# A change to a kernel

A Trainium2 kernel in Tile. Each change is traced through the code before it is run; then its result is given, and at the end why.

## The inputs

From the reference program:

~~~python
D_MODEL = 1024
BATCH = 1
SEQ = 512
DEPTH = 2
HEAD_DIM = 64
CONV_CH = D_MODEL // 4
CONV_WIDTH = 31
ATT_WIDTH = 3 * D_MODEL // 8
N_ATT_HEADS = ATT_WIDTH // HEAD_DIM
DILATION_PAIRS = ((128, 1), (512, 4), (2048, 16))
ATT_BLOCK = 128
ALIBI_MAX_EXP = 8.0
MASK_VALUE = -1e30
REC_WIDTH = 3 * D_MODEL // 8
REC_KEY_DIM = 64
REC_VAL_DIM = 64
N_REC_HEADS = REC_WIDTH // REC_VAL_DIM
REC_KEY_WIDTH = N_REC_HEADS * REC_KEY_DIM
REC_CHUNK = 64
F_TINY = 1e-30
MIX_WIDTH = CONV_CH + ATT_WIDTH + REC_WIDTH
IN_SPLITS = (CONV_CH, CONV_CH, ATT_WIDTH, ATT_WIDTH, ATT_WIDTH,
             REC_KEY_WIDTH, REC_KEY_WIDTH, REC_KEY_WIDTH, REC_WIDTH, REC_WIDTH)
IN_COLS = sum(IN_SPLITS)
D_FF = ((8 * D_MODEL // 3 + 127) // 128) * 128
FFN_CONV_WIDTH = 3
N_MOD = 6
EPS = 1e-6
CHUNK = 64
Q_BLOCK = 128
ATT_HEADS = 8
ATT_HEAD_DIM = 64
IDX_HEADS = 8
IDX_DIM = 64
TOPK_MAX = 256
ROPE_THETA = 500000.0
ROPE_FRACTION_DIV = 4
GLA_HEADS = 4
GLA_DK = 128
GLA_DV = 256
GLA_TAU = 16.0
def setup_inputs(seed=0):
    out = dict(first_inputs(seed))
    for name, value in second_inputs(seed + 1).items():
        if name != "x":
            out[name + "_2"] = value
    return out
def setup_inputs(seed=0):
    import zlib
    import numpy as np
    out = dict(_drawn_inputs(seed))
    spreads = {}
    factors = {'norm1_w': 3.302,
     'conv_a_b': 8.0,
     'ln_a_w': 6.109,
     'ln_a_b': 8.0,
     'lb_gamma': 4.219,
     'rec_norm_w': 5.41,
     'gla_w_gate_2': 2.768,
     'gla_b_gate_2': 6.17,
     'gla_norm_g_2': 8.0,
     'b_mix_out_2': 2.726,
     'conv_b_2': 5.939,
     'norm2_w': 2.877}
    for name, (base, spread) in spreads.items():
        noise = np.random.default_rng([zlib.crc32(name.encode()), seed]).standard_normal(out[name].shape)
        drawn = base * np.exp(spread * noise) if base else spread * noise
        out[name] = __import__('jax').numpy.asarray(drawn.astype(out[name].dtype))
    for name, factor in factors.items():
        out[name] = (out[name] * factor).astype(out[name].dtype)
    return out
~~~

## The kernel

This version passes the check below. Parts that the changes do not touch are left out, as marked.

~~~python
import itertools
import math
from contextlib import ExitStack, contextmanager
import numpy as np
import concourse.bass as bass
import concourse.tile as tile
from concourse import mybir
F32 = mybir.dt.float32
F32R = mybir.dt.float32r
I32 = mybir.dt.int32
U8 = mybir.dt.uint8
AF = mybir.ActivationFunctionType
OP = mybir.AluOpType
PSUM = bass.MemoryType.PSUM
D = 1024
S = 512
NT = 8
EPS = 1e-6
LN_EPS = 1e-5
FF = 2816
NF = FF // 128
ALPHA = 4.0 ** 0.25
SLOPES = [float(np.float32(2.0 ** (-8.0 * i / 6))) for i in range(1, 7)]
OPEN = (4, 7, 8, 0, 2, 1, 3, 16)
FILL = (100, 115)
LAG = 2
OPEN_TAGS = "ppppssto"
TURN = ("ot", "pp")
TURN_AT = 3
CONV = (0, 210)
LEVELS = (1, 2, 4, 8, 16, 32, 64)
NEG = -1e30
ROPE_LAG = 10
IQ, GQ, AQ, AK, GR, GB, GA = 1, 5, 9, 13, 17, 25, 33
FIRST_UP = (0, NF, 1)
MIX2 = (40, 16, 8, 40, 38, 40, 96)
BANKS = {"p": 4, "s": 2, "t": 1, "o": 1}
LNEXP = "natural_log_exp_and_others"
HALF = (slice(0, 256), slice(256, 512))
FULL = slice(0, 512)
def _cols(v):
    v = np.asarray(v)
    return np.ascontiguousarray(v.reshape(-1, 128).T)
def _pack_cm(w):
    K, C = w.shape
    return w.reshape(K // 128, 128, C // 128, 128).transpose(2, 1, 0, 3)
def _pack_tm(w):
    C = w.shape[1]
    return w.reshape(2, 4, 128, C // 256, 256).transpose(3, 0, 2, 1, 4)
# ... lines 50 to 53 left out
def _offsets(spec):
    out, at = {}, 0
    for n, w in spec:
        out[n] = (at, at + w)
        at += w
    return out, at
OFF1, NV1 = _offsets(VEC1)
OFF2, NV2 = _offsets(VEC2)
INV = (1.0, 0.1939227432012558, 0.03760603070259094, 0.007292664609849453, 0.0014142135623842478,
       0.00027424818836152554, 5.3182957344688475e-05, 1.0313385246263351e-05)
def _constants():
# ... lines 65 to 70 left out
    m = np.zeros((128, 7, 128), np.float32)
    for i, n in enumerate(LEVELS):
        b = p // n
        m[:, i] = (b[:, None] // 2 == b[None, :] // 2) & (b[:, None] != b[None, :])
# ... lines 75 to 89 left out
def host_inputs(inp):
# ... lines 91 to 114 left out
    for l in range(2):
        for n, _ in VEC1:
# ... lines 117 to 121 left out
            elif n == "lb_gamma":
                t = lbg.reshape(2, 2, 6, 64).transpose(1, 3, 0, 2).reshape(128, 12)
            else:
                t = _cols(np.asarray(inp[n])[l])
            v[l, :, o0:o1] = t
# ... lines 127 to 149 left out
    for l in range(2):
        for n, _ in VEC2:
            o0, o1 = OFF2[n]
            src = np.asarray(inp[n + "_2"])[l]
            v[l, :, o0:o1] = (src.T.reshape(44, 128, 3).transpose(1, 0, 2).reshape(128, 132) if n == "conv_w"
                              else _cols(src))
    a["vec2"] = v
    a.update(_constants())
    return {k: np.ascontiguousarray(t) for k, t in a.items()}
def drain(g):
    while True:
        try:
            next(g)
        except StopIteration as e:
            return e.value
def weave(*threads):
    live = [[0.0, i, g, n] for i, (g, n) in enumerate(threads)]
    while live:
        t = min(live)
        try:
            t[0] += next(t[2]) / t[3]
        except StopIteration:
            live.remove(t)
def part(g, n):
    yield from itertools.islice(g, n)
def ready_when(cond, cost):
    while not cond():
        yield cost
def delay(g, n, cost):
    for _ in range(n):
        yield cost
    return (yield from g)
def alternate(a, b, cost):
    live = [a, b]
    while live:
        for g in list(live):
            try:
                next(g)
            except StopIteration:
                live.remove(g)
            yield cost
def late(g, n, f):
    yield from itertools.islice(g, n)
    f()
    return (yield from g)
class Net:
    def __init__(self, tc, I, out, es):
        self.tc, self.nc, self.I, self.out = tc, tc.nc, I, out
        self.n = 0
        self.other = self.pinned = self.unpin = None
        self.ntmp, self.kbufs, self.qbufs, self.vbufs, self.nv = 4, 2, 2, 2, 3
        self.pending = []
        self.gate = None
        nc = self.nc
        pool = lambda name, **k: es.enter_context(tc.tile_pool(name=name, bufs=1, **k))
        self.cp = pool("const")
        self.wp = pool("wts")
        self.hp = pool("hid")
        self.ps = pool("psum", space=PSUM)
        self.xd = es.enter_context(tc.tile_pool(name="xd", bufs=1, space=bass.MemoryType.DRAM))
        self.ident = self.one(self.cp, [128, 128], "ident")
        self.bones = self.one(self.cp, [128, 128], "bones")
        self.ones = self.one(self.cp, [128, 128], "ones")
        nc.vector.memset(self.ones, 1.0)
    def tile(self, pool, shape, tag, bufs, dt=F32):
        self.n += 1
        return pool.tile(shape, dt, name=f"{tag}_{self.n}", tag=tag, bufs=bufs)
    def one(self, pool, shape, name, dt=F32):
        return pool.tile(shape, dt, name=name, tag=name, bufs=1)
    def soon(self, n, f):
        self.pending.append([n, f])
    def tick(self, n=1):
        for p in self.pending:
            p[0] -= n
        due = [p for p in self.pending if p[0] <= 0]
        self.pending = [p for p in self.pending if p[0] > 0]
        for _, f in due:
            f()
    def bank(self, tag="p", shape=None):
        return self.tile(self.ps, shape or [128, S], tag, BANKS[tag])
    def load_x(self, src):
        self.xp = self.tc.alloc_tile_pool(name="x", bufs=1, side="right", reuse_waits="tile")
        self.x = [self.one(self.xp, [128, S], f"x{k}") for k in range(NT)]
        for k in range(NT):
            self.nc.sync.dma_start(self.x[k], src(k))
    def drop_x(self):
        self.xp.release()
    def store_x(self):
        self.n += 1
        d = self.xd.tile([128, NT, S], F32, name=f"xd{self.n}", tag="xd", bufs=1)
        for k in range(NT):
            self.nc.sync.dma_start(d[:, k], self.x[k])
        return lambda k: d[:, k]
    def split(self, H, L, src, eng=None):
        self.nc.scalar.copy(H, src)
        (eng or self.nc.vector).tensor_sub(L, src, H.bitcast(F32))
    def weights(self, src, pool=None):
# ... lines 247 to 249 left out
        for i in range(0, n, step):
            c = min(step, n - i)
            raw = self.tile(self.wp, [128, step, m], "wraw", 4)
            self.nc.sync.dma_start(raw[:, :c], src[:, i:i + c])
            H = self.tile(pool or self.wp, [128, step, m], "wH", 4 if pool else 6, F32R)
            L = self.tile(pool or self.wp, [128, step, m], "wL", 4 if pool else 6, F32R)
            self.split(H[:, :c], L[:, :c], raw[:, :c], self.nc.gpsimd)
            out += [(H[:, j], L[:, j]) for j in range(c)]
        return out
    def mm3(self, out, a, b, start, stop, **kw):
        mm = self.nc.tensor.matmul
        self.product = first = mm(out, a[0], b[0], start=start, stop=False, **kw)
        mm(out, a[0], b[1], start=False, stop=False, **kw)
        mm(out, a[1], b[0], start=False, stop=stop, **kw)
        return first
    def dense(self, src, xs, order=None):
        return drain(self.dense_steps(src, xs, order))
    def dense_tm(self, src, xs):
        return drain(self.dense_tm_steps(src, xs))
    def dense_steps(self, src, xs, order=None):
        order = order or range(len(xs))
        p = self.bank()
        K = len(xs)
        for k0 in range(0, K, 8):
            k1 = min(K, k0 + 8)
            w = self.weights(src[:, k0:k1])
            for i in range(k0, k1):
                k = order[i]
                self.mm3(p, w[k - k0], xs[k], i == 0, i == K - 1)
                self.tick()
                yield 0.65
        return p
    def tm_step(self, p, t, k, w, xs):
        x = xs[k]
        tk = slice(t * 128, t * 128 + 128)
        ins = self.mm3(p[t // 2][:, t % 2], (x[0][:, tk], x[1][:, tk]), w, k == 0 and t % 2 == 0, k == 7,
                       skip_group_check=True)
        if k == 0:
            if t % 2:
                self.after(ins, self.opened)
            self.opened = ins
    def dense_tm_steps(self, src, xs):
        p = [self.bank(shape=[128, 2, 256]) for _ in range(2)]
        for c in range(2):
            w = self.weights(src[c])
            for t in range(4):
                for j in range(4):
                    self.tm_step(p, t, 4 * c + j, w[j], xs)
                self.tick(2)
                yield 1.3
        return [p[t // 2][:, t % 2] for t in range(4)]
    def turn(self, P, srcs, xs, order, norm, starts={}):
        K = len(xs)
        order = order or range(K)
        starts, keys = list(starts.values()), list(starts)
        first = [self.weights(s, P) for s in starts[:2]]
        last = [self.weights(s) for s in srcs.values()]
        first += [self.weights(s) for s in starts[2:]]
        for a, sl in enumerate(HALF):
            for i, (ct, w) in enumerate(zip(srcs, last)):
                p = self.bank(TURN[a][i], [128, 256])
                for n, k in enumerate(order):
                    self.mm3(p, w[k], (xs[k][0][:, sl], xs[k][1][:, sl]), n == 0, n == K - 1)
                    if a == 1 and i == 0 and n == 6:
                        norm.begin(0)
# ... lines 315 to 317 left out
        ps = [self.bank() for _ in starts]
        for a, sl in enumerate(HALF):
            for k in range(8):
                if a == 0 and k == TURN_AT:
# ... lines 322 to 328 left out
    def after(self, ins, first):
        self.tc.add_manual_dep(getattr(ins, "ins", ins), getattr(first, "ins", first).name,
                               mybir.DependencyInfo(mybir.DependencyClass.NoSync, mybir.DependencyReason.DATA),
                               reason="bank opened")
    def behind(self, ins):
        if self.gate is not None:
            self.after(ins, self.gate)
    def hidden(self):
        return (self.tile(self.hp, [128, S], "hH", 8, F32R), self.tile(self.hp, [128, S], "hL", 8, F32R))
    def epst(self, v):
        name = f"eps{v}"
        if name not in self.__dict__:
            t = self.one(self.cp, [128, 1], name)
            self.nc.vector.memset(t, v)
            self.__dict__[name] = t
        return self.__dict__[name]
    def table(self, ins):
        self.other = ins
    def lnexp(self):
        self.pinned = self.nc.scalar.preload_act_table_set(LNEXP)
        if self.other is not None:
            self.after(self.pinned, self.other)
    def sigmoid(self, out, src, **kw):
        ins = self.nc.scalar.activation(out, src, AF.Sigmoid, **kw)
        if self.unpin is not None:
            self.after(ins, self.unpin)
            self.unpin = None
        self.table(ins)
    def act(self, out, src, func, **kw):
        ins = self.nc.scalar.activation(out, src, func, **kw)
        if self.pinned is not None:
            self.after(ins, self.pinned)
        self.unpin = ins
    def rsqrt(self, pool, tag, bufs, p, eps, scale, shape=None):
        r = self.tile(pool, shape or list(p.shape), tag, bufs)
        self.act(r, p, AF.Ln, bias=self.epst(eps)[:p.shape[0]], scale=scale)
        self.act(r, r, AF.Exp, scale=-0.5)
        return r
class RmsNorm:
    def __init__(self, N, P, update, w, sh):
        self.N, self.P, self.update, self.w, self.sh = N, P, update, w, sh
        self.acc = N.tile(P, [128, S], "y", 4)
        self.hs, self.r = [], None
    def take(self, k, p, sl):
        N, nc = self.N, self.N.nc
        self.update(k, p, sl)
        if k == 0:
            nc.scalar.square(self.acc[:, sl], N.x[k][:, sl])
        else:
            q = N.tile(self.P, [128, S], "y", 4)
            nc.scalar.square(q[:, sl], N.x[k][:, sl])
            nc.vector.tensor_add(self.acc[:, sl], self.acc[:, sl], q[:, sl])
    def begin(self, a):
        N = self.N
        p = N.bank("s", [128, 256])
        N.nc.tensor.matmul(p, N.ones, self.acc[:, HALF[a]], start=True, stop=True)
        self.r = N.rsqrt(self.P, "rs", 2, p, EPS, 1.0 / D)
    def emit(self, a, ks):
        N, nc, sl = self.N, self.N.nc, HALF[a]
        for k in ks:
            if a == 0:
                self.hs.append(N.hidden())
            H, L = (t[:, sl] for t in self.hs[k])
            x, w = N.x[k][:, sl], self.w[:, k:k + 1]
            if self.sh is None:
                nc.vector.scalar_tensor_tensor(x, x, w, self.r, op0=OP.mult, op1=OP.mult)
                N.split(H, L, x)
            else:
                sh = self.sh[:, k:k + 1]
                t = N.tile(self.P, [128, S], "y", 4)[:, :256]
# ... lines 399 to 401 left out
def silu_c(N, P, pool):
# ... lines 403 to 409 left out
    for i in range(2):
        p = N.bank("o")
        nc.tensor.matmul(p, N.ones[0:1], row[:, S * i:S * i + S], start=True, stop=True)
        nc.scalar.copy(c[:, S * i:S * i + S], p)
    return c
def ada(N, l, c, mod, vec, order, pool, bufs):
    nc = N.nc
    for j in order:
        yield
        w = N.tile(pool, [128, D], "ada", bufs)
        nc.sync.dma_start(w, N.I["w_ada"][l, j])
        ins = nc.vector.scalar_tensor_tensor(w, w, 1.0, c, op0=OP.mult, op1=OP.mult, accum_out=mod[:, j:j + 1])
        if bufs == 1:
            N.after(ins, N.product)
        nc.vector.tensor_add(mod[:, j:j + 1], mod[:, j:j + 1], vec[:, j:j + 1])
def gated(N, mod, vec, which, name):
    nc = N.nc
    sh, sc = (0, 8) if which == 1 else (24, 32)
    o = OFF1[name][0]
    w = N.one(N.cp, [128, 8], f"gw{which}")
    nc.vector.scalar_tensor_tensor(w, mod[:, sc:sc + 8], 1.0, vec[:, o:o + 8], op0=OP.add, op1=OP.mult)
    return w, mod[:, sh:sh + 8]
def conv_pad(N, P, pv, pg):
    nc = N.nc
    g = N.tile(P, [128, S], "tmp", N.ntmp)
    N.sigmoid(g, pg)
    pad = N.tile(P, [128, S + 30], "pad", 2)
    nc.gpsimd.memset(pad[:, :15], 0.0)
    nc.gpsimd.memset(pad[:, S + 15:], 0.0)
    nc.vector.tensor_mul(pad[:, 15:S + 15], pv, g)
    return pad
def conv_taps(N, P, vec, pads, ys, i):
    nc = N.nc
    pad = pads[i]
    y = N.tile(P, [128, S], "cv", 2)
    w0, b0 = OFF1["conv_a_w"][0] + 31 * i, OFF1["conv_a_b"][0] + i
    nc.scalar.activation(y, pad[:, :S], AF.Identity, scale=vec[:, w0:w0 + 1], bias=vec[:, b0:b0 + 1])
    for j in range(1, 31):
        yield 1
        w = vec[:, w0 + j:w0 + j + 1]
        nc.vector.scalar_tensor_tensor(y, pad[:, j:j + S], w, y, op0=OP.mult, op1=OP.add)
    ys[i] = y
def conv_norm(N, P, vec, ys):
# ... lines 453 to 456 left out
        nc.tensor.matmul(p, N.ones, ys[i], start=i == 0, stop=i == 1)
    sq = []
    for i in range(2):
        nc.vector.scalar_tensor_tensor(ys[i], p, -1.0 / 256, ys[i], op0=OP.mult, op1=OP.add)
        q = N.tile(P, [128, S], "tmp", N.ntmp)
# ... lines 462 to 465 left out
    for i in range(2):
        nc.tensor.matmul(p, N.ones, sq[i], start=i == 0, stop=i == 1)
    r = N.rsqrt(P, "tmp", N.ntmp, p, EPS, 1.0 / 256)
    w0, b0 = OFF1["ln_a_w"][0], OFF1["ln_a_b"][0]
    for i in range(2):
# ... lines 471 to 473 left out
def conv_silu(N, P, ys):
    for i in range(2):
        g = N.tile(P, [128, S], "tmp", N.ntmp)
        N.sigmoid(g, ys[i])
        N.nc.vector.tensor_mul(ys[i], ys[i], g)
def values(N, P, ps, vt, g):
    v = N.tile(P, [128, 4, 256], "V", N.nv)
    for t in range(4):
        N.nc.scalar.copy(v[:, t], ps[t])
    vt[g] = v
def head_values(N, P, vt, h):
    nc = N.nc
    g, i = divmod(h, 4)
    v = N.tile(P, [128, 4, 128], "VJ", N.vbufs, F32R)
    src = vt[g][:, :, 64 * i:64 * i + 64]
    nc.scalar.copy(v[:, :, :64], src)
    nc.gpsimd.tensor_sub(v[:, :, 64:], src, v[:, :, :64].bitcast(F32))
    return v
def weighted_values(N, P, v, SH, SL, dst, n=4):
    nc = N.nc
    o = N.bank("o", [128, 256])
    for i in range(n):
        nc.tensor.matmul(o, v[:, i], SH[:, i], start=i == 0, stop=False)
        nc.tensor.matmul(o, v[:, i], SL[:, i], start=False, stop=i == n - 1)
    lo = N.tile(P, [64, 256], "lo", 2)
    nc.scalar.copy(lo, o[64:128])
    nc.vector.tensor_add(dst, o[:64], lo)
def weight_tiles(N, P):
    return [N.tile(P, [128, 4, 256], "W", 6, F32R) for _ in range(2)]
class Recurrence:
    def __init__(self, N, P, vec, l, sib):
        self.N, self.P, self.vec = N, P, vec
        self.sib = sib
        nc = N.nc
        o = OFF1["lb_gamma"][0]
        g0, g1 = vec[:, o:o + 6], vec[:, o + 6:o + 12]
        lb = N.one(P, [128, 6], "lb")
        oml = N.one(P, [128, 6], "oml")
        if l == 0:
            nc.vector.memset(lb, 0.0)
        else:
            m = N.one(P, [128, 6], "lbm")
            e0 = N.one(P, [128, 6], "lbe0")
            nc.vector.tensor_max(m, g0, g1)
            nc.vector.tensor_sub(e0, g0, m)
            nc.vector.tensor_sub(lb, g1, m)
            N.act(e0, e0, AF.Exp)
            N.act(lb, lb, AF.Exp)
            nc.vector.tensor_add(e0, e0, lb)
            nc.vector.reciprocal(e0, e0)
            nc.vector.tensor_mul(lb, lb, e0)
        nc.vector.tensor_scalar(oml, lb, -1.0, 1.0, op0=OP.mult, op1=OP.add)
        self.lb, self.oml = lb, oml
        self.q = {}
    def queries(self, p, j):
        N, P, nc = self.N, self.P, self.N.nc
        g = N.tile(P, [128, S], "tmp", N.ntmp)
        N.sigmoid(g, p)
        for h in range(2):
            q = N.tile(P, [128, S], "rq", 2)
            r = slice(64 * h, 64 * h + 64)
            for d in range(2):
                nc.vector.tensor_mul(q[64 * d:64 * d + 64], p[r], g[r])
            self.q[2 * j + h] = q
    def gates(self, p, h):
        N, P, nc = self.N, self.P, self.N.nc
        F = N.tile(P, [128, S], "rF", 3)
        K = N.tile(P, [128, S], "rK", 4)
        N.sigmoid(F, p)
        N.sigmoid(K, p, scale=-1.0)
        nc.vector.tensor_scalar(F, F, self.oml[:, h:h + 1], self.lb[:, h:h + 1], op0=OP.mult, op1=OP.add)
        nc.vector.tensor_scalar(F, F, 1e-30, None, op0=OP.max)
        nc.vector.tensor_scalar(K, K, self.oml[:, h:h + 1], None, op0=OP.mult)
        return F, K
    def start(self, h, F, K):
        N, P, nc = self.N, self.P, self.N.nc
        f, b = slice(0, 64), slice(64, 128)
        q = self.q.pop(h)
        A = N.tile(P, [128, S], "qs", N.qbufs)
        B = N.tile(P, [128, S], "ks", N.kbufs)
        nc.vector.tensor_mul(A[f], q[f], F[f])
        nc.vector.tensor_mul(B[b], q[b], F[b])
        nc.scalar.copy(A[b], K[b])
        nc.scalar.copy(B[f], K[f])
        acc = N.tile(P, [128, 4, 128], "kl", N.kbufs)
        p = N.bank("s")
        for i in range(4):
            t = slice(128 * i, 128 * i + 128)
            nc.tensor.matmul(p[:, t], K[:, t], q[:, t], start=True, stop=True)
        nc.scalar.copy(acc, p.rearrange("p (b t) -> p b t", b=4))
        T = [F]
        for n in LEVELS:
            t = N.tile(P, [128, S // (2 * n)], f"rT{n}", 2)
# ... lines 567 to 570 left out
    def level(self, lev, A, B, K, acc, T):
        N, P, nc = self.N, self.P, self.N.nc
# ... lines 573 to 575 left out
        R = N.tile(P, [128, S], "rR", 2)
        nc.gpsimd.memset(R, 0.0)
        nc.scalar.copy(v(R, f, 1), v(A, f, 1))
        nc.scalar.copy(v(R, b, 0), v(B, b, 0))
        yield 1
        p = N.bank("s")
        for i in range(4):
            t = slice(128 * i, 128 * i + 128)
            nc.tensor.matmul(p[:, t], K[:, t], R[:, t], start=True, stop=True)
        p = p.rearrange("p (b t) -> p b t", b=4)
        if n < 64:
            nc.vector.copy_predicated(acc, self.sib[:, lev, None, :].to_broadcast([128, 4, 128]), p)
        else:
            nc.scalar.copy(acc[f, :, 64:], p[f, :, 64:])
            nc.scalar.copy(acc[b, :, :64], p[b, :, :64])
        self.grow(lev, A, B, T)
        if n < 64:
            nc.scalar.copy(v(K, f, 0), v(B, f, 0))
            nc.scalar.copy(v(K, b, 1), v(A, b, 1))
    def grow(self, lev, A, B, T):
        nc = self.N.nc
        n = (LEVELS + (128,))[lev]
        v = lambda t, c: t.rearrange("p (m c n) -> p m c n", c=2, n=n)[:, :, c]
        tt = lambda c: T[lev].rearrange("p (m c) -> p m c", c=2)[:, :, c, None].to_broadcast([128, S // (2 * n), n])
        nc.vector.tensor_mul(v(A, 1), v(A, 1), tt(0))
        nc.gpsimd.tensor_mul(v(B, 0), v(B, 0), tt(1))
    def cross(self, A, B, K, acc, T):
        N, P, nc = self.N, self.P, self.N.nc
        mm = nc.tensor.matmul
        f, b = slice(0, 64), slice(64, 128)
        blk = [slice(128 * i, 128 * i + 128) for i in range(4)]
        cr = [N.bank("s", [128, 2, 128]) for _ in range(2)]
        for c, r, k, q in ((0, f, B, A), (1, b, A, B)):
            for h in range(2):
                i = 2 * h + c
                mm(cr[c][:, h], k[r, blk[i]], q[r, blk[i ^ 1]], start=True, stop=True)
        W = [weight_tiles(N, P)]
        def near(h):
            SH, SL = W[h]
            for c in range(2):
                i = 2 * h + c
                N.split(SH[:, i, blk[c]], SL[:, i, blk[c]], acc[:, i])
                N.split(SH[:, i, blk[1 - c]], SL[:, i, blk[1 - c]], cr[c][:, h])
        near(0)
        W.append(weight_tiles(N, P))
        near(1)
        self.grow(7, A, B, T)
        for h, r, k, q in ((0, b, A, B), (1, f, B, A)):
            p = N.bank("s", [128, 2, 256])
            k0 = 2 * (1 - h)
            for i in range(2):
                mm(p[:, i], k[r, blk[k0 + i]], q[r, 256 * h:256 * h + 256], start=True, stop=True)
            SH, SL = W[h]
            N.split(SH[:, k0:k0 + 2], SL[:, k0:k0 + 2], p)
            yield SH, SL
    def head(self, h, FK, vt, o):
        N, P = self.N, self.P
        yield from ready_when(lambda: h in FK, 1)
        x = self.start(h, *FK.pop(h))
        yield 1
        for lev in range(len(LEVELS)):
            yield from self.level(lev, *x)
            yield 1
        yield from ready_when(lambda: h // 4 in vt, 1)
        v = head_values(N, P, vt, h)
        for a, W in enumerate(self.cross(*x)):
            yield 1
            weighted_values(N, P, v, *W, o[:, 256 * a:256 * a + 256])
            yield 1
    def finish(self, o, pg, mixed):
        N, P, nc = self.N, self.P, self.N.nc
        sq = N.tile(P, [128, S], "tmp", N.ntmp)
        nc.scalar.square(sq, o)
        yield 0.6
        p = N.bank("s")
        nc.tensor.matmul(p, N.bones, sq, start=True, stop=True)
        r = N.rsqrt(P, "tmp", N.ntmp, p, EPS, 1.0 / 64)
        nc.vector.tensor_mul(o, o, r)
        nc.vector.tensor_mul(o, o, pg)
        N.split(*mixed, o)
def q_part(N, P, q, odd, scale):
    nc = N.nc
    r = slice(64, 128) if odd else slice(0, 64)
    o = slice(0, 64) if odd else slice(64, 128)
    qs = N.tile(P, [128, S], "qs", N.qbufs, F32R)
    N.behind(nc.scalar.activation(qs[r], q[r], AF.Copy, scale=scale))
    nc.vector.scalar_tensor_tensor(qs[o], q[r], scale, qs[r].bitcast(F32), op0=OP.mult, op1=OP.subtract)
    return qs, r
def qk_parts(N, P, q, k, kl, odd, scale):
    nc = N.nc
    qs, r = q_part(N, P, q, odd, scale)
    o = slice(0, 64) if odd else slice(64, 128)
    ks = N.tile(P, [128, S], "ks", N.kbufs, F32R)
    N.behind(nc.scalar.copy(ks[r], k[r]))
    N.behind(nc.scalar.copy(ks[o], k[r]))
    nc.vector.tensor_sub(kl[r], k[r], ks[r].bitcast(F32))
    return qs, ks, kl, r
def softmax_rows(N, P, p, bias, w):
    nc = N.nc
    s = N.tile(P, [128, S], "tmp", N.ntmp)[:, :w]
    st = N.tile(P, [128, 3], "st3", 6)
    nc.vector.tensor_tensor_reduce(s, p[:, :w], bias, -1.0, 3e38, op0=OP.add, op1=OP.min, accum_out=st[:, 0:1])
    N.act(s, s, AF.Exp, scale=-1.0, bias=st[:, 0:1], accum_out=st[:, 1:2])
    nc.vector.reciprocal(st[:, 2:3], st[:, 1:2])
    nc.vector.tensor_scalar(s, s, st[:, 2:3], None, op0=OP.mult)
    return s
def transpose_probs(N, s, nk, qt, SH, SL):
    nc = N.nc
    p = N.bank("t", [128, 4, 128])
    for kt in range(nk):
        nc.tensor.transpose(p[:, kt], s[:, 128 * kt:128 * kt + 128], N.ident)
    o = slice(128 * (qt % 2), 128 * (qt % 2) + 128)
    N.split(SH[:, :nk, o], SL[:, :nk, o], p[:, :nk])
def key_parts(N, P):
    return N.tile(P, [128, S], "kl", N.kbufs, F32R)
def attention_head(N, P, q, k, kl, vt, h, out, bias, e, causal):
# ... lines 692 to 695 left out
    for a in range(2):
        W = weight_tiles(N, P)
        nk = 2 + 2 * a if causal else 4
        if causal:
            for y in W:
                nc.gpsimd.memset(y[:, nk - 1, :128].bitcast(F32), 0.0)
        for t in (2 * a, 2 * a + 1):
            tk = slice(128 * t, 128 * t + 128)
            n = t + 1 if causal else 4
            w, wm = 128 * n, max(256, 128 * n)
            p = N.bank("s")
            nc.tensor.matmul(p[:, :wm], qh[:, tk], kh[:, :wm], start=True, stop=False)
            nc.tensor.matmul(p[:, :wm], qh[r, tk], klo[r, :wm], start=False, stop=True)
            s = softmax_rows(N, P, p, bias(t), w)
            yield 1
# ... lines 711 to 715 left out
def dilated_head(N, P, h, q, k, kl, vt, out):
    tab = N.tile(P, [128, 896], "alibi", 2)
    N.nc.sync.dma_start(tab, N.I["alibi"][h])
    return attention_head(N, P, q, k, kl, vt, h + 6, out, lambda t: tab[:, 384 - 128 * t:896 - 128 * t], h % 2, False)
def opening(N, P, c, mod, vec):
    nc, I = N.nc, N.I
    acc = N.tile(P, [128, S], "acc", 1)
    nc.scalar.square(acc, N.x[0])
    N.lnexp()
    for k in range(1, NT):
        q = N.tile(P, [128, S], "sq", 3)
        nc.scalar.square(q, N.x[k])
        nc.vector.tensor_add(acc, acc, q)
    p = N.bank("s")
    nc.tensor.matmul(p, N.ones, acc, start=True, stop=True)
    r = N.rsqrt(P, "rs", 1, p, EPS, 1.0 / D)
    ps = [N.bank(t) for t in OPEN_TAGS]
    steps = ada(N, 0, c, mod, vec, [j for k in range(8) for j in (k, 8 + k)], P, 6)
    next(steps)
    o = OFF1["norm1_w"][0]
    hs = []
    for k in range(NT):
        for _ in range(2):
            next(steps, None)
        W = N.weights(I["w1open"][k])
        w, sh = N.tile(P, [128, 1], "w1", 2), mod[:, k:k + 1]
        nc.vector.scalar_tensor_tensor(w, mod[:, 8 + k:9 + k], 1.0, vec[:, o + k:o + k + 1], op0=OP.add, op1=OP.mult)
        t = N.tile(P, [128, S], "nt", 2)
        nc.vector.scalar_tensor_tensor(t, N.x[k], w, r, op0=OP.mult, op1=OP.mult)
# ... lines 745 to 747 left out
        hs.append(h)
        for i, p in enumerate(ps):
            N.mm3(p, W[i], h, k == 0, k == 7)
    return hs, dict(zip(OPEN, ps))
def block1_layer(N, l, mod, vec, sib, src, step, hs, ready):
    nc, I = N.nc, N.I
    N.drop_x()
    with N.tc.tile_pool(name="mix1", bufs=1, reuse_waits="tile") as P:
        def cm(i, take):
            p = ready.pop(i) if i in ready else (yield from N.dense_steps(I["w1cm"][l, i], hs))
            step(1)
            take(p)
        rec = Recurrence(N, P, vec, l, sib)
        vt, FK, pads, qk = {}, {}, [], {}
        orec = [N.tile(P, [128, S], "orec", 3) for _ in range(3)]
        oatt = [N.tile(P, [128, S], "oatt", 3) for _ in range(3)]
        def gates(j):
            yield from cm(4 + j, lambda p: rec.queries(p, j))
            for h in (2 * j, 2 * j + 1):
                yield from cm(7 + h, lambda p: FK.__setitem__(h, rec.gates(p, h)))
        def vals(g):
            ps = yield from N.dense_tm_steps(I["w1tm"][l, g], hs)
            values(N, P, ps, vt, g)
        def conv_in():
            for i in range(2):
                pv = []
                yield from cm(i, pv.append)
                yield from cm(2 + i, lambda p: pads.append(conv_pad(N, P, pv[0], p)))
        def gate_out():
            for j in range(3):
                def take(p):
                    g = N.tile(P, [128, S], "sg", 3)
                    N.sigmoid(g, p)
                    o = OFF1["rec_norm_w"][0] + j
                    nc.vector.scalar_tensor_tensor(g, p, vec[:, o:o + 1], g, op0=OP.mult, op1=OP.mult)
                    sg.append(g)
                yield from cm(13 + j, take)
        def qk_in(j):
            ts = []
            for base in (16, 19):
                def take(p):
                    t = N.tile(P, [128, S], "qk", 4)
                    nc.scalar.copy(t, p)
                    ts.append(t)
                yield from cm(base + j, take)
            qk[j] = ts
        sg, ys, kls, done = [], [None, None], {}, set()
        mixed, first = [], {}
        order = (5, 6, 7, 0, 1, 2, 3, 4)
        chain = itertools.chain
        def heads(e):
            for j in range(3):
                yield from rec.head(2 * j + e, FK, vt, orec[j][64 * e:64 * e + 64])
            if e == 0:
                N.lnexp()
            for j in range(3):
                yield from ready_when(lambda: j in qk and (2 * j + e + 6) // 4 in vt, 1)
                if j not in kls:
                    kls[j] = key_parts(N, P)
                yield from dilated_head(N, P, 2 * j + e, *qk[j], kls[j], vt, oatt[j][64 * e:64 * e + 64])
                done.add((j, e))
        def conv():
            for i in range(2):
                yield from ready_when(lambda: len(pads) > i, 1)
                yield from conv_taps(N, P, vec, pads, ys, i)
            N.lnexp()
            yield from conv_norm(N, P, vec, ys)
            conv_silu(N, P, ys)
        def finish():
            mixed.extend(N.hidden() for _ in range(8))
            yield 0
            yield from ready_when(lambda: len(sg) == 3, 0.5)
            for i in range(3):
                yield from rec.finish(orec[i], sg[i], mixed[5 + i])
                yield 1
            for i in range(2):
                N.split(*mixed[i], ys[i])
            for j in range(2):
                yield from ready_when(lambda: {(j, 0), (j, 1)} <= done, 0.5)
                N.split(*mixed[2 + j], oatt[j])
        def out(ct):
            first[ct] = yield from N.dense_steps(I["w1out"][l, ct], mixed, order)
        drain(chain(gates(0), vals(0)))
        early = [out(ct) for ct in range(3)]
        fill = chain(conv_in(), gates(1), gates(2), vals(1), gate_out(), qk_in(0), vals(2), qk_in(1), qk_in(2),
# ... lines 833 to 837 left out
    def update(ct, p, sl):
        x = N.x[ct][:, sl]
        nc.vector.scalar_tensor_tensor(x, p, mod[:, 16 + ct:17 + ct], x, op0=OP.mult, op1=OP.add)
    with N.tc.tile_pool(name="turn", bufs=1, reuse_waits="tile") as P:
        N.lnexp()
        norm = RmsNorm(N, P, update, *gated(N, mod, vec, 2, "norm2_w"))
        for ct in range(6):
            if ct < 3:
                drain(early[ct])
            norm.take(ct, first.pop(ct) if ct < 3 else N.dense(I["w1out"][l, ct], mixed, order), FULL)
        ready = N.turn(P, {ct: I["w1out"][l, ct] for ct in (6, 7)}, mixed, order, norm,
                       {i: I["w1up"][l, i] for i in FIRST_UP})
    return norm.hs, ready
def block1_ffn(N, l, mod, vec, step, hs, ready, norm, starts):
    nc, I = N.nc, N.I
    def update(ct, p, sl):
        x = N.x[ct][:, sl]
        nc.vector.scalar_tensor_tensor(x, p, mod[:, 40 + ct:41 + ct], x, op0=OP.mult, op1=OP.add)
    return ffn(N, hs, ready, I["w1up"][l], I["w1dn"][l], vec[:, OFF1["conv_f_w"][0]:OFF1["conv_f_w"][1]],
               (-1, 0, 1), AF.Gelu, None, lambda P: RmsNorm(N, P, update, *norm()), starts, step)
def block1(N, I2):
    nc, I = N.nc, N.I
    with N.tc.tile_pool(name="b1", bufs=1) as B:
# ... lines 861 to 865 left out
        with N.tc.tile_pool(name="open", bufs=1, reuse_waits="tile") as P:
# ... lines 867 to 878 left out
        def steps(g):
            def step(n):
                for _ in range(n):
                    if next(g, 0) is not None:
                        break
            return step
        def tables():
            yield from rope_tables(N, N.tile(B, [128, D], "ada", 1), c, freq)
        src = lambda k: I["x"][:, k]
        work = itertools.chain(ada(N, 0, c, mods[0], vecs[0], range(16, 48), B, 1),
                               ada(N, 1, c, mods[1], vecs[1], range(48), B, 1),
                               [None] * 50, tables())
        step = steps(work)
        for l in range(2):
            hs, ready = block1_layer(N, l, mods[l], vecs[l], sib, src, step, hs, ready)
            if l == 0:
# ... lines 895 to 897 left out
                src = N.store_x()
            else:
                return block1_ffn(N, l, mods[l], vecs[l], step, hs, ready, lambda: (fn, None), I2)
def ffn(N, hs, ready, up, dn, taps, shifts, act, bias, norm, starts, step):
    nc = N.nc
    with N.tc.tile_pool(name="ffn", bufs=1, reuse_waits="tile") as P:
        a = []
        for j in range(NF):
            ys = []
            for s in range(2):
                ct = j + NF * s
                p = ready.pop(ct) if ct in ready else N.dense(up[ct], hs)
                step(1)
                y = N.tile(P, [128, S], "y", 4)
                c = taps[:, 3 * ct:3 * ct + 3]
                mid = shifts.index(0)
                if bias is None:
                    nc.scalar.activation(y, p, AF.Copy, scale=c[:, mid:mid + 1])
                else:
                    nc.scalar.activation(y, p, AF.Identity, scale=c[:, mid:mid + 1], bias=bias[:, ct:ct + 1])
                for i, d in enumerate(shifts):
                    if d < 0:
                        nc.vector.scalar_tensor_tensor(y[:, -d:], p[:, :S + d], c[:, i:i + 1], y[:, -d:],
# ... lines 921 to 927 left out
            H = N.tile(P, [128, S], "aH", NF, F32R)
            L = N.tile(P, [128, S], "aL", NF, F32R)
# ... lines 930 to 937 left out
TWO_PI = 2.0 * math.pi
MAGIC = 12582912.0
def rope_tables(N, tab, tmp, f):
    nc = N.nc
    cs, sn, ang, k = tab[:, :S], tab[:, S:], tmp[:, :S], tmp[:, S:]
    pi = k.bitcast(I32)
    nc.sync.dma_start(pi, N.I["pos"].to_broadcast([128, S]))
# ... lines 945 to 968 left out
    N.tabs = N.xd.tile([128, 2, S], F32, name="tabs", tag="tabs", bufs=1)
    nc.sync.dma_start(N.tabs.rearrange("p a b -> p (a b)"), tab)
class Rope:
    def __init__(self, N, P, tab):
        self.N = N
        self.cs, self.sn = tab[:, 0], tab[:, 1]
        self.ys = [N.one(P, [128, S], f"swap{i}") for i in range(3)]
        for y in self.ys:
            N.nc.gpsimd.memset(y, 0.0)
        self.n = 0
    def begin(self, x):
        y = self.ys[self.n % len(self.ys)]
        self.n += 1
        for e in (0, 64):
            self.N.nc.sync.dma_start(y[e:e + 8], x[e + 8:e + 16])
            self.N.nc.sync.dma_start(y[e + 8:e + 16], x[e:e + 8])
        return lambda: self.end(x, y)
    def end(self, x, y):
        N, nc = self.N, self.N.nc
        for ins in (nc.vector.tensor_mul(x, x, self.cs), nc.vector.tensor_mul(y, y, self.sn)):
            N.after(ins, N.product)
        nc.vector.tensor_add(x, x, y)
def rotated(N, P, src, hs, rope, out, ready=None):
    for j in range(4):
        p = ready.pop(0) if ready else (yield from N.dense_steps(src[j], hs))
        x = N.tile(P, [128, S], "X", 8)
        N.nc.scalar.copy(x, p)
        end = rope.begin(x)
        def finish(end=end, x=x):
            end()
            out.append(x)
        N.soon(ROPE_LAG, finish)
def index_parts(N, P, p, rope):
    nc = N.nc
    mc = N.tile(P, [128, S], "tmp", N.ntmp)
    nc.scalar.copy(mc, p)
    glr = N.tile(P, [96, 2, S], "W", 6, F32R)
    one = N.tile(P, [32, S], "tmp", N.ntmp)
# ... lines 1007 to 1012 left out
    w8 = N.tile(P, [128, 4, 8], "w8", 1)
    nc.vector.tensor_scalar(w8, p[:, :, :8], 8.0 ** -0.5, None, op0=OP.mult)
    end = rope.begin(mc)
    kH = N.tile(P, [128, S], "ks", N.kbufs, F32R)
    kL = N.tile(P, [128, S], "kl", N.kbufs, F32R)
    def keys():
        end()
        for r in (slice(0, 64), slice(64, 128)):
            nc.scalar.copy(kH[r], mc[:64])
            nc.vector.tensor_sub(kL[r], mc[:64], kH[:64].bitcast(F32))
    return glr, w8, kH, kL, keys
def stacked(N, out, src, low):
    nc = N.nc
    for i, l in enumerate((0,) + low):
        o = out[32 * i:32 * i + 32]
        if l:
            nc.vector.tensor_sub(o, src, out[:32].bitcast(F32))
        else:
            nc.scalar.copy(o, src)
def index_scores(N, P, iq, w8, kH, kL, sc):
    nc = N.nc
    for h in range(8):
        yield from ready_when(lambda: len(iq) > h // 2, 1)
        qs, r = q_part(N, P, iq[h // 2], h % 2, 0.125)
        for t in range(1, 4):
# ... lines 1038 to 1042 left out
            y = N.tile(P, [128, S], "tmp", N.ntmp)
# ... lines 1044 to 1053 left out
def top_keys(N, P, sc):
    nc = N.nc
    for t in range(1, 4):
        w = 128 * (t + 1)
        s = sc[t][:, :w]
        for _ in range(16):
            m8 = N.tile(P, [128, 8], "m8", 3)
            nc.vector.max(m8, s)
            nc.vector.match_replace(s, m8, s, -2e30)
            yield t + 1
        nc.vector.tensor_scalar(s, s, -1.5e30, NEG, op0=OP.is_gt, op1=OP.mult)
def sparse_attention(N, P, aq, ak, vt, bias, outs):
    def heads(e):
        for j in range(4):
            if j not in kl:
                kl[j] = key_parts(N, P)
                out[j] = N.tile(P, [128, S], "tmp", N.ntmp)
            yield from attention_head(N, P, aq[j], ak[j], kl[j], vt, 2 * j + e, out[j][64 * e:64 * e + 64],
                                      lambda t: bias[t][:, :128 * t + 128], e, True)
            done.add((j, e))
            if {(j, 0), (j, 1)} <= done:
                outs[j] = (N.tile(P, [128, S], "X", 8, F32R), N.tile(P, [128, S], "X", 8, F32R))
                N.split(*outs[j], out[j], N.nc.gpsimd)
    kl, out, done = {}, {}, set()
    return heads(0), delay(heads(1), 5, 1)
class Gla:
    def __init__(self, N, P, l, tri, chunks, vec):
        self.N, self.P, self.l, self.tri, self.chunks, self.vec = N, P, l, tri, chunks, vec
        self.kd, self.q, self.vt, self.o, self.outs = [], [], [], [], []
    def decays(self, glr):
        N, P, nc = self.N, self.P, self.N.nc
        mm = nc.tensor.matmul
        raw = N.tile(P, [32, S], "tmp", N.ntmp)
# ... lines 1087 to 1091 left out
        for t in range(4):
            p = N.bank("o")
            mm(p, glr[:, 128 * t:128 * t + 128], wg, start=True, stop=True)
            y = N.tile(P, [128, S], "G", 16)
# ... lines 1096 to 1103 left out
        for t in range(4):
            H, L = (N.tile(P, [128, S], "tmp", N.ntmp, F32R) for _ in range(2))
# ... lines 1106 to 1111 left out
            y = N.tile(P, [128, S], "G", 16)
# ... lines 1113 to 1115 left out
        e = N.tile(P, [8, S], "tmp", N.ntmp)
        N.act(e, total, AF.Exp, scale=1.0 / 16)
# ... lines 1118 to 1121 left out
        self.et = N.tile(P, [128, 4, 8], "et", 1)
        nc.scalar.copy(self.et, p)
    def keys(self, hs):
        for g in range(2):
            ps = yield from self.N.dense_tm_steps(self.N.I["w2tm"][self.l, g], hs)
            for t in range(4):
                o = self.kd[t][:, 256 * g:256 * g + 256]
                self.N.nc.vector.tensor_mul(o, o, ps[t])
    def queries(self, hs):
        N = self.N
        for h in range(4):
            p = yield from N.dense_steps(N.I["w2cm"][self.l, GQ + h], hs)
            y = N.tile(self.P, [128, S], "G", 16)
            N.nc.scalar.activation(y, p, AF.Copy, scale=128.0 ** -0.5)
            self.q.append(y)
    def values(self, hs):
        N, P, nc = self.N, self.P, self.N.nc
        for h in range(4):
            ps = yield from N.dense_tm_steps(N.I["w2tm"][self.l, 2 + h], hs)
            v = N.tile(P, [128, 4, 256], "V", N.nv)
            m = N.tile(P, [128, 4], "vm", 2)
            for t in range(4):
                nc.scalar.activation(v[:, t], ps[t], AF.Copy, accum_out=m[:, t:t + 1])
            nc.vector.tensor_scalar(m, m, 1.0 / 256, None, op0=OP.mult)
            nc.gpsimd.tensor_sub(v, v, m[:, :, None].to_broadcast([128, 4, 256]))
            self.vt.append(v)
    def scan(self):
        N, P, nc = self.N, self.P, self.N.nc
        mm = nc.tensor.matmul
        st, later = None, []
        self.o = [N.tile(P, [128, 2, S], "W", 6) for _ in range(4)]
        for c in range(8):
            t, r = c // 2, slice(64 * (c % 2), 64 * (c % 2) + 64)
            new = [N.tile(P, [128, 2, 256], "st", 4) for _ in range(2)]
# ... lines 1156 to 1174 left out
    def read(self, c, h, s):
        N, nc = self.N, self.N.nc
        if h == 0:
            self.bank = N.bank(("o", "t")[c % 2], [128, 4, 2, 64])
        tk = slice(64 * c, 64 * c + 64)
        for i in range(2):
            nc.tensor.matmul(self.bank[:, h, i], s[:, 128 * i:128 * i + 128], self.q[h][:, tk], start=True, stop=True)
        N.gate = nc.scalar.copy(self.o[h][:, :, tk], self.bank[:, h])
    def norm(self, a, h):
        N, P, nc = self.N, self.P, self.N.nc
        o = self.o[h][:, :, HALF[a]]
        sq = N.tile(P, [128, 2, 256], "tmp", N.ntmp)
        nc.scalar.square(sq, o)
        nc.vector.tensor_add(sq[:, 0], sq[:, 0], sq[:, 1])
        p = N.bank("s", [128, 256])
        nc.tensor.matmul(p, N.ones, sq[:, 0], start=True, stop=True)
        r = N.rsqrt(P, "lo", 2, p, LN_EPS, 1.0 / 256)
        nc.gpsimd.tensor_mul(o, o, r[:, None, :].to_broadcast([128, 2, 256]))
    def gated(self, hs):
        N, P, nc = self.N, self.P, self.N.nc
        N.soon(3, lambda: [self.norm(1, h) for h in range(2)])
        N.soon(6, lambda: [self.norm(1, h) for h in range(2, 4)])
        for k in range(8):
            p = yield from N.dense_steps(N.I["w2cm"][self.l, GR + k], hs)
            g = N.tile(P, [128, S], "tmp", N.ntmp)
# ... lines 1200 to 1203 left out
            H = N.tile(P, [128, S], "G", 16, F32R)
            L = N.tile(P, [128, S], "G", 16, F32R)
            N.split(H, L, g, nc.gpsimd)
            self.outs.append((H, L))
class DeepNorm:
    def __init__(self, N, P, bias, g, b, out=None):
        self.N, self.P, self.bias, self.g, self.b, self.out = N, P, bias, g, b, out
        self.hs = []
        if bias is not None:
            for k in range(NT):
                N.nc.scalar.activation(N.x[k], N.x[k], AF.Identity, scale=ALPHA, bias=bias[:, k:k + 1])
        self.c, self.a1, self.a2 = (N.tile(P, [128, S], "y", 4) for _ in range(3))
    def take(self, k, p, sl):
        N, P, nc = self.N, self.P, self.N.nc
# ... lines 1218 to 1229 left out
        else:
            nc.vector.tensor_add(x, x, p)
            q = N.tile(P, [128, S], "y", 4)[:, sl]
# ... lines 1233 to 1235 left out
    def begin(self, a):
        N, P, nc = self.N, self.P, self.N.nc
        p = [N.bank("s", [128, 256]) for _ in range(2)]
        for t, acc in zip(p, (self.a1, self.a2)):
            nc.tensor.matmul(t, N.ones, acc[:, HALF[a]], start=True, stop=True)
        self.m = m = N.tile(P, [128, 256], "rs", 4)
        nc.scalar.mul(m, p[0], 1.0 / D)
        self.r = r = N.tile(P, [128, 256], "rs", 4)
        nc.scalar.activation(r, p[0], AF.Square, scale=1.0 / D)
        nc.vector.scalar_tensor_tensor(r, p[1], 1.0 / D, r, op0=OP.mult, op1=OP.subtract)
        N.act(r, r, AF.Ln, bias=N.epst(LN_EPS))
        N.act(r, r, AF.Exp, scale=-0.5)
    def emit(self, a, ks):
        N, nc, sl = self.N, self.N.nc, HALF[a]
        for k in ks:
# ... lines 1251 to 1260 left out
            H, L = (t[:, sl] for t in self.hs[k])
            N.split(H, L, x, nc.gpsimd)
def block2(N, hs, ready, out):
    nc, I = N.nc, N.I
    N.ntmp, N.kbufs, N.qbufs, N.vbufs, N.nv = 4, 2, 2, 2, 4
    with N.tc.tile_pool(name="b2", bufs=1) as B:
        tri = N.one(B, [128, 128], "tri", F32R)
        with N.tc.tile_pool(name="tri", bufs=1) as P:
# ... lines 1269 to 1280 left out
        for l in range(2):
            vec = N.tile(B, [128, NV2], "vec2", 1)
            nc.sync.dma_start(vec, I["vec2"][l])
            V = lambda n: vec[:, OFF2[n][0]:OFF2[n][1]]
            src = N.store_x()
            N.drop_x()
            with N.tc.tile_pool(name="mix2", bufs=1, reuse_waits="tile") as P:
# ... lines 1288 to 1292 left out
                sc = [b0] + [N.tile(P, [128, S], "sc", 3) for _ in range(3)]
# ... lines 1294 to 1304 left out
                def att_values():
                    for g in range(2):
                        ps = yield from N.dense_tm_steps(tm[6 + g], hs)
                        values(N, P, ps, vt, g)
                def gates_b():
                    for ct in range(8):
                        p = yield from N.dense_steps(cm[GB + ct], hs)
                        if ct in (0, 2):
                            v = N.tile(P, [128, 4, 256], "V", 4).rearrange("p a b -> p (a b)")
                        y = v[:, S * (ct % 2):S * (ct % 2) + S] if ct < 4 else N.tile(P, [128, S], "st", 4)
                        N.sigmoid(y, p)
                        mb.append(y)
                def gla_out():
                    for ct in range(8):
                        p = yield from N.dense_steps(I["pgla"][l, ct], gla.outs)
                        nc.vector.tensor_mul(mb[ct], mb[ct], p)
# ... lines 1321 to 1324 left out
                for ct in range(8):
                    p = N.dense(cm[GA + ct], hs)
                    y = N.tile(P, [128, S], "G", 16)
                    N.sigmoid(y, p)
                    sa.append(y)
                for ct in range(8):
# ... lines 1331 to 1334 left out
                    H, L = N.hidden()
# ... lines 1336 to 1338 left out
            with N.tc.tile_pool(name="turn", bufs=1, reuse_waits="tile") as Q:
# ... lines 1340 to 1349 left out
def second_starts(I, l):
    return {i: I["w2cm"][l, i] for i in (0, IQ, IQ + 1)}
def build(tc, I, out):
    with ExitStack() as es:
        N = Net(tc, I, out, es)
        hs, ready = block1(N, second_starts(I, 0))
        block2(N, hs, ready, out)
        N.drop_x()
def kernel(**inputs):
# ... lines 1359 to 1361 left out
    arrays, I = {}, {}
    for name, a in host_inputs(inputs).items():
        arrays["in_" + name] = a
        I[name] = nc.dram_tensor("in_" + name, a.shape, mybir.dt.from_np(a.dtype), kind="ExternalInput").ap()
    out = nc.dram_tensor("out", (128, NT, S), F32, kind="ExternalOutput").ap()
# ... lines 1367 to 1372 left out
~~~

## The check

Each version is built for the chip and then run in the instruction-level simulator with its race detector on. The run must end, and the outputs must be finite and agree with the reference within bounds. A version can fail by a data race, a semaphore race, a deadlock, NaN or inf, wrong values, a read of memory that it has not written, or a refusal by the build. The simulator fills memory that was never written with NaN and refuses most reads of bytes that still belong to an earlier tile. Tile gives a tile its slot at its first write; tiles of one tag take their slots in the order in which the code first writes them, while other ready work may be reordered; a deadlock over slots is found when the kernel is built.

## Change 1, to the kernel above

~~~diff
--- before.py
+++ after.py
@@ -1,6 +1,6 @@
 import itertools
 import math
-from contextlib import ExitStack, contextmanager
+from contextlib import ExitStack
 import numpy as np
 import concourse.bass as bass
 import concourse.tile as tile
@@ -179,19 +179,6 @@
     for _ in range(n):
         yield cost
     return (yield from g)
-def alternate(a, b, cost):
-    live = [a, b]
-    while live:
-        for g in list(live):
-            try:
-                next(g)
-            except StopIteration:
-                live.remove(g)
-            yield cost
-def late(g, n, f):
-    yield from itertools.islice(g, n)
-    f()
-    return (yield from g)
 class Net:
     def __init__(self, tc, I, out, es):
         self.tc, self.nc, self.I, self.out = tc, tc.nc, I, out
@@ -264,8 +251,6 @@
         return first
     def dense(self, src, xs, order=None):
         return drain(self.dense_steps(src, xs, order))
-    def dense_tm(self, src, xs):
-        return drain(self.dense_tm_steps(src, xs))
     def dense_steps(self, src, xs, order=None):
         order = order or range(len(xs))
         p = self.bank()
@@ -623,11 +608,26 @@
         for h, r, k, q in ((0, b, A, B), (1, f, B, A)):
             p = N.bank("s", [128, 2, 256])
             k0 = 2 * (1 - h)
+            ops = self.far_parts(k[r, 128 * k0:128 * k0 + 256], q[r, 256 * h:256 * h + 256], r, b if r is f else f)
+            yield None
+            kH, qs, kL = ops
             for i in range(2):
-                mm(p[:, i], k[r, blk[k0 + i]], q[r, 256 * h:256 * h + 256], start=True, stop=True)
+                mm(p[:, i], kH[:, blk[i]], qs, start=True, stop=False)
+                mm(p[:, i], kL[r, blk[i]], qs[r], start=False, stop=True)
             SH, SL = W[h]
             N.split(SH[:, k0:k0 + 2], SL[:, k0:k0 + 2], p)
             yield SH, SL
+    def far_parts(self, k, q, r, o):
+        N, P, nc = self.N, self.P, self.N.nc
+        t = N.tile(P, [128, S], "rR", 2, F32R)
+        kH, qs = t[:, :256], t[:, 256:]
+        kL = N.tile(P, [128, S], "tmp", N.ntmp, F32R)[:, :256]
+        nc.scalar.copy(kH[r], k)
+        nc.scalar.copy(kH[o], k)
+        nc.scalar.copy(qs[r], q)
+        nc.vector.tensor_sub(kL[r], k, kH[r].bitcast(F32))
+        nc.vector.tensor_sub(qs[o], q, qs[r].bitcast(F32))
+        return kH, qs, kL
     def head(self, h, FK, vt, o):
         N, P = self.N, self.P
         yield from ready_when(lambda: h in FK, 1)
@@ -638,9 +638,13 @@
             yield 1
         yield from ready_when(lambda: h // 4 in vt, 1)
         v = head_values(N, P, vt, h)
-        for a, W in enumerate(self.cross(*x)):
+        a = 0
+        for W in self.cross(*x):
             yield 1
+            if W is None:
+                continue
             weighted_values(N, P, v, *W, o[:, 256 * a:256 * a + 256])
+            a += 1
             yield 1
     def finish(self, o, pg, mixed):
         N, P, nc = self.N, self.P, self.N.nc
~~~

### Trace

1. The diff, in order.
   - The import drops `contextmanager`. `alternate`, `late` and `Net.dense_tm` are deleted.
   - `cross`: the far product, two plain fp32 matmuls per half, becomes a call to `far_parts`, a `yield None`, then two F32R matmuls per 128-key block into `p` (tag "s", [128,2,256]).
   - `far_parts` is new: one "rR" tile [128,512] F32R split into `kH` and `qs`, and one "tmp" tile F32R of which 256 columns are used.
   - `head`: the `enumerate` becomes a hand counter `a` that skips the `None` items.

2. Deleted names. The printed callers use `drain`, `weave`, `part`, `ready_when`, `delay` and `dense_tm_steps`; no printed line calls `alternate`, `late`, `dense_tm` or `contextmanager`. Lines 833 to 837 of `block1_layer`, where the threads are put together, are left out, and nothing is guessed about them. None of the deleted code carried a wait.

3. Are the key indices right? The old line read `k[r, blk[k0 + i]]`.
   - For h=0, r=b, k=A, q=B, k0=2. `far_parts` gets `A[64:128, 256:512]` and `B[64:128, 0:256]`, with o = `f`. Then `kH[:, blk[0]]` is old block 2 and `kH[:, blk[1]]` is old block 3.
   - For h=1, r=f, k=B, q=A, k0=0. It gets `B[0:64, 0:256]` and `A[0:64, 256:512]`, with o = `b`. Blocks 0 and 1 follow.
   - blk[0] and blk[1] end at column 256, the width of `kH` and `kL`. The old mapping is kept.

4. Does the split give the same product? Rows r of `kH` and `qs` hold hi(k) and hi(q). Rows o hold hi(k) again and q − hi(q). The 128-row matmul gives kH·qH + kH·qL. The second, `kL[r, blk[i]], qs[r]`, adds (k − kH)·qH. Only low times low is absent, the same term that `mm3` omits. The parts pair up correctly, so no wrong value arises here.

5. Is each byte written before it is read?
   - `kH[r]` and `kH[o]` together cover 128 partitions × 256 columns.
   - `qs[r]` comes from `scalar.copy` and `qs[o]` from `tensor_sub`, covering the other 256 columns.
   - `kL[r]` alone is written, and only `kL[r]` is read.
   - The bitcast reads `kH[r]` and `qs[r]` follow their copies in code, and Tile tracks those dependencies. No NaN half is left in a 128-row operand.

6. Operand legality.
   - `tensor_sub(kL[r], k, kH[r])`: both SBUF inputs start at r's partition (0 or 64).
   - `tensor_sub(qs[o], q, qs[r])`: both inputs again start at r and only the output is in the other half. The Trainium skill's VectorE page warns of two SBUF inputs that start in different quadrants; neither instruction has that.
   - `scalar.copy(kH[o], k)` moves 64 partitions across, as `ks[o]` from `k[r]` does in `qk_parts`.
   - The F32R operands of every new matmul come from instructions that write F32R tiles. The moving width is 256, which meets the floor `max(256, 128 * n)` used in attention. `kL[r]` and `qs[r]` start at the same partition. Nothing here invites a refusal.

7. PSUM. `p` is 2×256 fp32, 2 KiB, one bank. The order is: i=0 start, i=0 accumulate and stop, i=1 start, i=1 accumulate and stop. The start of i=1 clears the written bits of the whole bank, as the Trainium skill's PSUM page states, but i=0 has already stopped and its data stays. No matmul adds to i=0 afterwards. The 64-row and 128-row matmuls share row groups, so they are not disjoint row tiles writing one bank together.

8. `p = N.bank("s", ...)` now stands before the yield while its first write comes after. Could it hold a bank while another thread wants "s"? A slot is given at first write, so between the two moments no bank is taken. The two `cr` banks were read by `near(0)` and `near(1)` before that point.

9. Tag "rR", 2 slots, is now held across a yield.
   - `level` holds R over its `yield 1` and reads it in the same call afterwards. `far_parts` holds t over one yield, and its last readers are the four matmuls after it.
   - One head thread therefore has at most one rR with readers still to be written: the last R is read before `cross`, and t of h=0 is read before t of h=1 is written.
   - `heads(0)` and `heads(1)` together need 2, which is the count. With one slot held by thread X, thread Y's R after R finds the other slot, whose readers stand earlier in code. Slots come from a free pool, so Y does not wait for X's.

10. Tag "tmp", 4 slots. Is there a cycle? Each recurrence head can now hold one over a yield, so 2. `conv_norm` makes two `sq`; its yields fall in lines left out. `finish` holds one `sq` over `yield 0.6`. All at once would be 5. But `finish` first needs three `sg`, late in the fill chain, and `queries` and `conv_pad` take and free theirs inside one call. An attention head already holds its `s` over `yield 1`, so one held tmp per head thread is not new to the pool. Overlap of every holder at one moment cannot be excluded from the printed lines, yet none shows it.

11. Tag "W", 6 slots. A head writes 4 in `cross` before its first yield.
   - Formerly it had 4 pending over one yield, then 2 over the next. Now 4 are pending over two yields (after `None`, then after the tile pair) and 2 over three.
   - If the other head enters `cross` while 4 are pending, 8 are wanted and the build would find a cycle.
   - Each head has one start yield and two per level, about 15 steps, before `cross`. The gates for 2j and 2j+1 are produced one after another, for j=1 and 2 with a dense of 8 steps between, which may separate those heads by more than two steps; both heads also lengthen alike. While 2 are pending, the other head's 4 still fit in 6. The spacing itself depends on the unseen weave.

12. `head`: `a` advances only for a real pair, so `o[:, 0:256]` gets h=0 and `o[:, 256:512]` gets h=1. Had `enumerate` stayed, the offsets would have been 256 and 768; the explicit counter prevents that. On `None` the generator yields 1 and continues, and `cross` resumes at `kH, qs, kL = ops`.

13. SBUF space. No new tag appears, and both tiles have the [128,512] 4-byte size of their tag's other tiles in the printed code, so the pool does not grow. A and B are still read after `grow(7)` and nothing rewrites them later in the head.

14. Weighing. Arithmetic, indices, coverage, operand rules and PSUM groups close on printed lines. What stays open is a slot cycle in "W" or "tmp" through the longer holds, which needs a coincidence of threads that the printed lines do not show. The riskiest new access is the rR tile held across `yield None`; it closes on one pending rR per head against `"rR", 2`. The forecast is a pass, with deadlock as the next likeliest result.

Verdict before the run: it passes the check (chance of passing: 80 in 100).

### Result

The version deadlocked.

~~~text
DeadlockException: Deadlock detected!
Tile alibi_629_3160 (needed by I-3161, InstDMACopy from kernel.py::722) is waiting for a slot of tag 'alibi' of pool 'mix1' (bufs=2); all of that tag's slots are held by alibi_554_2865, alibi_558_2880.
Tile VJ_555_2867 (needed by I-2868, InstTensorCopy from kernel.py::474) is waiting for a slot of tag 'VJ' of pool 'mix1' (bufs=2); all of that tag's slots are held by VJ_511_2631, VJ_521_2670.
Tile qs_556_2870 (needed by I-2871, InstActivation from kernel.py::665) is waiting for a slot of tag 'qs' of pool 'mix1' (bufs=2); all of that tag's slots are held by qs_423_2176, qs_436_2221.
Tile ks_557_2873 (needed by I-2874, InstTensorCopy from kernel.py::673) is waiting for a slot of tag 'ks' of pool 'mix1' (bufs=2); all of that tag's slots are held by ks_424_2177, ks_437_2222.
Tile W_526_2689 (needed by I-2691, InstTensorCopy from kernel.py::231) is waiting for a slot of tag 'W' of pool 'mix1' (bufs=6); all of that tag's slots are held by W_514_2640, W_515_2641, W_516_2650, W_517_2651, W_524_2679, W_525_2680.
Tile s_518_2662 (needed by I-2721, InstMatmult from kernel.py::615) is waiting for a slot of tag 's' of pool 'psum' (bufs=2); all of that tag's slots are held by s_522_2673, s_523_2674.
Tile o_533_2757 (needed by I-2758, InstMatmult from kernel.py::481) is waiting for a slot of tag 'o' of pool 'psum' (bufs=1); all of that tag's slots are held by o_531_2745.
Tile rR_536_2770 (needed by I-2772, InstTensorCopy from kernel.py::625) is waiting for a slot of tag 'rR' of pool 'mix1' (bufs=2); all of that tag's slots are held by rR_519_2663, rR_529_2702.
Tile qk_656_3254 (needed by I-3255, InstTensorCopy from kernel.py::794) is waiting for a slot of tag 'qk' of pool 'mix1' (bufs=4); all of that tag's slots are held by qk_470_2380, qk_487_2479, qk_581_2959, qk_614_3094.
[cut]
~~~

## Trying a fix

Step 11 found it: at the first `yield None`, W_514 to W_517 are pending; the other head takes W_524, W_525 and needs W_526. Its s_522, s_523 await that `near(1)`, while s_518, needed to release the first head's tiles, awaits them. Only this yield must go.

~~~diff
--- before.py
+++ after.py
@@ -610,5 +610,6 @@
             k0 = 2 * (1 - h)
             ops = self.far_parts(k[r, 128 * k0:128 * k0 + 256], q[r, 256 * h:256 * h + 256], r, b if r is f else f)
-            yield None
+            if h:
+                yield None
             kH, qs, kL = ops
             for i in range(2):
~~~

The first far product now enters the code before another head can take the "s" banks. Where four W tiles remain pending, `weighted_values` can free the first pair without "s". At the second half's yield only two are pending, so 2 + 4 fits 6, and one rR per head fits 2. No space is added. The remaining risk is the "tmp" tile held over that yield beside threads in left-out lines; a pass is likely. Chance of passing: 84 in 100.

The patched version passed the check.

The run confirms that dropping the first yield ends the deadlock; the patched version was not run on a chip. The patch cures the fault and gives up the first half's pause between `far_parts` and its matmuls; the split product and the second yield stay. "Step 11 found it" is too much: step 11 has the "W" overlap, not the link through "s". "Only this yield must go" holds as between the two yields, since the second stays and the version passes; that nothing else would cure it is unproven: eight "W" slots were not tried.

## Why change 1 failed

The deciding rule is the build's, stated with the check: a tile takes its slot at its first write, and tiles of one tag are first written in code order. Naming a bank reserves nothing. Before the change, `cross` wrote the first far bank and split it into `W[0]` with no yield between, so `weighted_values` could free that pair without another "s" bank, and a sibling found 2 + 2 "W" slots.

On a chip. The build stops while the instructions are being ordered, so no program exists and nothing reaches a chip.

The trace in hindsight. Step 8 stopped short: its sentences hold, but they are no all-clear. It saw that `p = N.bank("s", ...)` precedes the yield and is first written after it, and answered "between the two moments no bank is taken". That is the hazard itself: the sibling's two `cr` banks can take both of `BANKS` "s" first. It checked only the same head's `cr` banks.

Step 11 reached the "W" overlap but put it aside on a spacing of the heads that was assumed; `ready_when` can realign threads. Its claim that eight wanted tiles make a cycle is also too simple: where the first far product is already split, `W[0]` drains and the wait ends. Formerly two tiles stayed pending over two further yields, not one.

Step 14 named the rR tile held across `yield None` the riskiest access. The patched version still holds one across the second yield and passes, so the "rR" wait in the message is likely a consequence.

Step 2 also lists `weave` and `part` among names that printed callers use, though no printed line calls either; that slip did not bear on the result.

To carry over. When a yield is put between filling some slots and first writing a tile of another small tag, run each other thread that uses those tags through its own code at the yield, a sibling in the same code included, and follow each held slot to the instruction that frees it across both tags.
